# A change to a kernel

A Trainium2 kernel in Tile for eight cores. Each change is traced through the code before it is run; then its result is given, and at the end why.

## The inputs

From the reference program:

~~~python
D_MODEL = 1024
BATCH = 1
SEQ = 256
DEPTH = 1
DEC_BATCH = 1
DEC_SEQ = 2048
PAST_LEN = 256
GRID_W = 64
CONV_DIM = 512
CONV_WIDTH = 31
N_HEADS = 8
QK_NOPE = 64
QK_ROPE = 32
V_DIM = 64
Q_LORA = 256
KV_LORA = 128
N_EXPERTS = 16
EXPERT_FF = 512
EC_FACTOR = 2
ROPE_BASE = 10000.0
Q_BLOCK = 128
EPS = 1e-6
IN_SIZES = (2 * CONV_DIM, Q_LORA, KV_LORA, QK_ROPE, 2 * D_MODEL)
IN_COLS = sum(IN_SIZES)
IN_SPLITS = tuple(int(s) for s in np.cumsum(IN_SIZES)[:-1])
kernel_name = 'hybrid_conformer_mla_ec_moe_diffusion_step'
~~~

The reference program's inputs, by name, type and shape, before any split over the cores:

~~~text
x_prompt: bfloat16 [1, 256, 1024]
x_sample: bfloat16 [1, 2048, 1024]
cache_ckv: bfloat16 [1, 1, 256, 128]
cache_kpe: bfloat16 [1, 1, 256, 32]
c: bfloat16 [1, 1024]
c_ctx: bfloat16 [1024]
w_ada: bfloat16 [1, 1024, 6144]
b_ada: bfloat16 [1, 6144]
norm1: bfloat16 [1, 1024]
w_in: bfloat16 [1, 1024, 3488]
conv_dw: bfloat16 [1, 31, 512]
conv_dw_b: bfloat16 [1, 512]
conv_ln_g: bfloat16 [1, 512]
conv_ln_b: bfloat16 [1, 512]
w_conv_out: bfloat16 [1, 512, 1024]
q_norm: bfloat16 [1, 256]
w_qb: bfloat16 [1, 256, 768]
kv_norm: bfloat16 [1, 128]
w_kvb: bfloat16 [1, 128, 1024]
w_o_mla: bfloat16 [1, 512, 1024]
w_out: bfloat16 [1, 1024, 1024]
norm2: bfloat16 [1, 1024]
w_router: bfloat16 [1, 1024, 16]
w_e_gate: bfloat16 [1, 16, 1024, 512]
w_e_up: bfloat16 [1, 16, 1024, 512]
w_e_down: bfloat16 [1, 16, 512, 1024]
final_norm: bfloat16 [1024]
~~~

## The kernel

This version passes the check below. Parts that the changes do not touch are left out, as marked.

~~~python
import numpy as np
import ml_dtypes
import concourse.bass as bass
from concourse import mybir
F32 = mybir.dt.float32
F32R = mybir.dt.float32r
F16 = mybir.dt.float16
BF16 = mybir.dt.bfloat16
I32 = mybir.dt.int32
U32 = mybir.dt.uint32
AF = mybir.ActivationFunctionType
OP = mybir.AluOpType
AX = mybir.AxisListType
ALL = ("core_a", "core_b", "hbm")
GROUPS = [list(range(8))]
EPS = 1e-6
def input_shard_spec():
    return {
        "w_ada": (None, None, ALL),
        "b_ada": (None, ALL),
        "w_qb": (None, None, ALL),
        "w_kvb": (None, None, ALL),
        "w_e_gate": (None, ALL, None, None),
        "w_e_up": (None, ALL, None, None),
        "w_e_down": (None, ALL, None, None),
    }
def _tables():
    n, half = 2048, 16
    rows = n // 64
    r = np.repeat(np.arange(rows), 64).astype(np.float32)
    c = np.tile(np.arange(64), rows).astype(np.float32)
    fr = (10000.0 ** (-np.arange(0, half, 2, dtype=np.float32) / half)).astype(np.float32)
    ar, ac = r[:, None] * fr, c[:, None] * fr
    cos = np.concatenate([np.cos(ar), np.cos(ar), np.cos(ac), np.cos(ac)], 1).astype(np.float32)
    sin = np.concatenate([-np.sin(ar), np.sin(ar), -np.sin(ac), np.sin(ac)], 1).astype(np.float32)
    tok = np.concatenate([cos, sin], 1)
    return tok, np.ascontiguousarray(tok.T)
def kernel(tc, ins, outs, dbg=None):
    nc = tc.nc
    P = 128
# ... lines 41 to 64 left out
    NR = 4
# ... lines 66 to 69 left out
    caps = np.tile(np.array([256.0, 32.0], np.float32), (128, 1))
# ... lines 71 to 84 left out
    with es:
        const = es.enter_context(tc.tile_pool(name="const", bufs=1))
        dram = es.enter_context(tc.tile_pool(name="dram", bufs=1, space=bass.MemoryType.DRAM))
        ps = es.enter_context(tc.tile_pool(name="ps", bufs=4, space=bass.MemoryType.PSUM))
        wk = es.enter_context(tc.tile_pool(name="wk", bufs=2))
        arena = es.enter_context(tc.tile_pool(name="arena", bufs=1))
        def A(shape, dt, off, name):
            return arena.tile(shape, dt, name=name, offset=off)
        R2, R3, R4, R5, R6, R7, R8, R9, R10 = 55808, 88064, 103936, 112128, 122304, 135456, 144672, 149792, 157984
        def mmt(shape=None, dt=F32):
            return ps.tile(shape or [P, 512], dt, tag="mm", bufs=4, name="mmt")
        def dump(name, ap, eng=None):
            if dbg is not None and name in dbg:
                (eng or nc.sync).dma_start(dbg[name], ap)
        V, S, G, T = nc.vector, nc.scalar, nc.gpsimd, nc.tensor
        id32 = const.tile([P, P], F32, name="id32")
        id16 = const.tile([P, P], F16, name="id16")
        idbf = const.tile([P, P], BF16, name="idbf")
        vrows = const.tile([64, P], BF16, name="vrows")
# ... lines 104 to 108 left out
        wsrc = ins["w_ada"][0].rearrange("(k p) c -> p k c", p=P)
        wisrc = ins["w_in"][0].rearrange("(k p) c -> p k c", p=P)
        nc.sync.dma_start(vrows[0:8, :], ins["c"][0, :].rearrange("(k p) -> k p", p=P))
        nc.sync.dma_start(vrows[8:16, :], ins["c_ctx"][:].rearrange("(k p) -> k p", p=P))
        nc.scalar.dma_start(idbf[:], c_idbf[:, :])
        nc.sync.dma_start(vrows[16:24, :], ins["norm1"][0, :].rearrange("(k p) -> k p", p=P))
        nc.scalar.dma_start(vrows[24:30, :], ins["b_ada"][0, :].rearrange("(k p) -> k p", p=P))
        nc.gpsimd.dma_start(vrows[30:34, :], ins["conv_dw_b"][0, :].rearrange("(k p) -> k p", p=P))
        nc.gpsimd.dma_start(vrows[34:38, :], ins["conv_ln_g"][0, :].rearrange("(k p) -> k p", p=P))
        nc.gpsimd.dma_start(vrows[38:42, :], ins["conv_ln_b"][0, :].rearrange("(k p) -> k p", p=P))
        nc.gpsimd.dma_start(vrows[42:50, :], ins["norm2"][0, :].rearrange("(k p) -> k p", p=P))
        dwr = const.tile([31, 512], BF16, name="dwr")
        nc.gpsimd.dma_start(dwr[:], ins["conv_dw"][0])
        for k in range(0, 8, 2):
            (nc.sync if k % 4 == 0 else nc.scalar).dma_start(wada[:, k:k + 2, :], wsrc[:, k:k + 2, :])
        nc.sync.dma_start(xt[0:128, 1, :], x_s[0, bass.ds(pid * 256 + 66, 128), :])
        nc.sync.dma_start(xt[62:128, 0, :], x_s[0, bass.ds(pid * 256, 66), :])
        nc.sync.dma_start(xt[0:62, 2, :], x_s[0, bass.ds(pid * 256 + 194, 62), :])
        nc.sync.dma_start(xt[30:62, 0, :], x_p[0, bass.ds(pid * 32, 32), :])
        nc.sync.dma_start(xt[0:15, 0, :], x_p[0, bass.ds(left * 32 + 17, 15), :])
        nc.sync.dma_start(xt[15:30, 0, :], x_p[0, bass.ds(right * 32, 15), :])
        nc.sync.dma_start(xt[62:77, 2, :], x_s[0, bass.ds(left * 256 + 241, 15), :])
        nc.sync.dma_start(xt[77:92, 2, :], x_s[0, bass.ds(right * 256, 15), :])
        nc.sync.dma_start(id32[:], c_id32[:, :])
        nc.sync.dma_start(id16[:], c_id16[:, :])
        nc.sync.dma_start(winA[:, :, 1024:1440], wisrc[:, :, 1024:1440])
        qkg = const.tile([P, 384], BF16, name="qkg")
        nc.sync.dma_start(qkg[:, 0:256], ins["q_norm"][0:1, :].broadcast_to([P, 256]))
        nc.sync.dma_start(qkg[:, 256:384], ins["kv_norm"][0:1, :].broadcast_to([P, 128]))
        rtok = const.tile([P, 3, 64], F32, name="rtok")
        nc.sync.dma_start(rtok[:, 1:3, :], c_tok[bass.ds(pid * 256, 256), :].rearrange("(a p) f -> p a f", p=P))
        V.memset(rtok[:, 0, 0:32], 1.0)
        V.memset(rtok[:, 0, 32:64], 0.0)
        mask = const.tile([P, 2], F32, name="mask")
        nc.sync.dma_start(mask[:], c_msk[bass.ds(pid, 1), :, :].rearrange("o p t -> (o p) t"))
        wkv = const.tile([P, 128], BF16, name="wkv")
        nc.sync.dma_start(wkv[:], ins["w_kvb"][0])
        wqr = const.tile([P, 2, 96], BF16, name="wqr")
        nc.sync.dma_start(wqr[:], ins["w_qb"][0].rearrange("(k p) c -> p k c", p=P))
        cck = const.tile([P, 2, 128], BF16, name="cck")
        nc.sync.dma_start(cck[:], ins["cache_ckv"][0, 0].rearrange("(a p) f -> p a f", p=P))
        ckp = const.tile([P, 2, 32], BF16, name="ckp")
        nc.sync.dma_start(ckp[:], ins["cache_kpe"][0, 0].rearrange("(a p) f -> p a f", p=P))
        for h in range(2):
            nc.sync.dma_start(winA[:, :, 512 - 512 * h:1024 - 512 * h], wisrc[:, :, 512 - 512 * h:1024 - 512 * h])
        rfeat = A([P, 2048], F32, R9, "rfeat")
        nc.sync.dma_start(rfeat[64:128, :], c_feat[:, :])
        wco = A([P, 4, 1024], BF16, R4, "wco")
        for q4 in range(4):
            c0 = 1440 + q4 * 512
            nc.sync.dma_start(winG[:, :, c0 - 1440:c0 - 928], wisrc[:, :, c0:c0 + 512])
            if q4 == 1:
                nc.sync.dma_start(wco[:], ins["w_conv_out"][0].rearrange("(k p) c -> p k c", p=P))
        onesh = const.tile([P, P], F16, name="onesh")
        V.memset(onesh[:], 1.0 / 512)
        onesb = const.tile([P, P], BF16, name="onesb")
        V.memset(onesb[:], 1.0 / 512)
        epst = const.tile([P, 1], F32, name="epst")
        V.memset(epst[:], EPS)
        negh = const.tile([P, 4], F32, name="negh")
        V.memset(negh[:], -0.5)
        pv = mmt([P, 512], BF16)
        T.transpose(pv[:, 0:64], vrows[:], idbf[0:64, 0:64])
        vc = const.tile([P, 64], F32, name="vc")
        V.tensor_copy(vc[:], pv[:, 0:64])
        sg = wk.tile([P, 16], F32, name="sg")
        S.activation(sg[:], vc[:, 0:16], AF.Tanh, scale=0.5)
        sl = wk.tile([P, 16], F32, name="sl")
        V.scalar_tensor_tensor(sl[:], sg[:], 1.0, vc[:, 0:16], OP.add, OP.mult)
        V.tensor_scalar(sl[:], sl[:], 0.5, None, OP.mult)
        st = const.tile([P, 8, 4], F16, name="st")
        for w in range(2):
            V.tensor_copy(st[:, :, w], sl[:, w * 8:(w + 1) * 8])
            V.tensor_tensor(st[:, :, 2 + w], sl[:, w * 8:(w + 1) * 8], st[:, :, w], OP.subtract)
        pm = mmt([P, 512])
        for j in range(6):
            for k in range(8):
                T.matmul(pm[:, j * 4:j * 4 + 4], wada[:, k, j * 128:(j + 1) * 128], st[:, k, :], start=(k == 0), stop=(k == 7))
        mtmp = wk.tile([P, 6, 4], F32, name="mtmp")
        V.tensor_copy(mtmp[:].rearrange("p a b -> p (a b)"), pm[:, 0:24])
        mloc = const.tile([P, 6, 2], F32, name="mloc")
        V.tensor_tensor(mloc[:], mtmp[:, :, 0:2], mtmp[:, :, 2:4], OP.add)
        V.tensor_tensor(mloc[:], mloc[:], vc[:, 24:30].unsqueeze(2).to_broadcast([P, 6, 2]), OP.add)
        mall = const.tile([P, 8, 12], F32, name="mall")
        with tc.collective(replica_groups=GROUPS, shared_outs=[mall[:]], sems=1) as cc:
            (recv,) = cc.sems
            inc = cc.remote_dma_broadcast_einops(mall[:], mloc[:].rearrange("p a b -> p (a b)"), remote_sem=recv, repeat="R p f -> S p R f")
            cc.wait_inc(recv, inc, acquire=[mall[:]])
        ss = const.tile([P, 4], F32, name="ss")
        V.memset(ss[:], 1.0)
        rs = const.tile([P, 4], F32, name="rs")
        xT = A([P, 8, 348], F32, R2 + 18432, "xT")
        xs = [None] * 3
        for t in (1, 0, 2):
            n = 128 if t < 2 else 92
            junk = wk.tile([P, 1024], BF16, name="junk", bufs=1)
            S.activation(junk[0:n, :], xt[0:n, t, :], AF.Square, accum_out=ss[0:n, t:t + 1])
        G.tensor_scalar(rs[:], ss[:], 1.0 / 1024, EPS, OP.mult, OP.add)
        G.tensor_tensor(rs[:], rs[:], negh[:], OP.pow)
        for t in (1, 0, 2):
            n = 128 if t < 2 else 92
            xs[t] = A([P, 1024], F32, R2 + 6144 + t * 4096, f"xs{t}")
            V.tensor_scalar(xs[t][0:n, :], xt[0:n, t, :], rs[0:n, t:t + 1], None, OP.mult)
        for k in range(8):
            px = mmt()
            for t in range(3):
                n = 128 if t < 2 else 92
# ... lines 216 to 218 left out
        a1 = const.tile([P, 8, 2], F32, name="a1")
        V.scalar_tensor_tensor(a1[:], mv[:, 8:16, :], 1.0, vc[:, 16:24].unsqueeze(2).to_broadcast([P, 8, 2]), OP.add, OP.mult)
        sh1 = mv
        hh = A([P, 8, 348], F16, R5, "hh")
        hl = A([P, 8, 288], F16, R5 + 5568, "hl")
        for k in range(8):
            htmp = wk.tile([P, 288], F32, name="htmp")
# ... lines 226 to 230 left out
        for (a, m) in ((0, 0), (15, 1), (318, 0), (333, 1)):
            G.tensor_scalar(hh[:, :, a:a + 15], hh[:, :, a:a + 15], mask[:, m:m + 1], None, OP.mult)
        snd = A([P, 7, 288], F16, R10, "snd")
        G.memset(snd[:, 6, :], 0.0)
        TT = ((0, 32), (32, 128), (160, 128))
        kvout = const.tile([32, 160], BF16, name="kvout")
        qs = const.tile([P, 6], F32, name="qs")
        V.memset(qs[:], 1.0)
        qr = const.tile([P, 6], F32, name="qr")
        pqs = [ps.tile([P, 512], F32, tag=tg, bufs=2, name="pq") for tg in ("o", "o", "st")]
# ... lines 241 to 244 left out
        for t, (o, n) in enumerate(TT):
# ... lines 246 to 250 left out
            junk = wk.tile([P, 1024], BF16, name="junk", bufs=1)
# ... lines 252 to 254 left out
        for t, (o, n) in enumerate(TT):
# ... lines 256 to 264 left out
            ksw = wk.tile([P, 32], F32, name="ksw")
# ... lines 266 to 283 left out
            V.tensor_tensor(snd[96:128, 6, o:o + n], pt[0:32, 384:384 + n], snd[64:96, 6, o:o + n], OP.subtract)
        gat = A([P, 8, 7, 288], F16, R2, "gat")
        kvd = dram.tile([32, 8, 160], BF16, name="kvd")
        with tc.collective(replica_groups=GROUPS, shared_outs=[gat[:], kvd[:]], sems=2) as cc:
# ... lines 288 to 295 left out
        dwT = const.tile([P, 4, 32], BF16, name="dwT")
        V.tensor_scalar(dwT[:, :, 0:31], pdw[:, 0:128].rearrange("p (a b) -> p a b", a=4)[:, :, 0:31], 0.5, None, OP.mult)
        hgb = const.tile([P, 8], F32, name="hgb")
        V.tensor_scalar(hgb[:], vc[:, 34:42], 0.5, None, OP.mult)
        diags = []
        for ch in range(4):
            dg = A([P, 31, 128], BF16, (R3, R3 + 7936, R7, R3)[ch], f"diag{ch}")
            diags.append(dg)
            G.tensor_tensor(dg[:], idbf[:].unsqueeze(1).to_broadcast([P, 31, 128]), dwT[:, ch, 0:31].unsqueeze(2).to_broadcast([P, 31, 128]), OP.mult)
        vt = A([P, 4, 348], F16, R6, "vt")
        cv = A([P, 4, 288], F32, R6 + 2784, "cv")
        cvh = A([P, 4, 288], F16, R6 + 9696, "cvh")
        for ch in range(4):
            pb = mmt()
            for k in range(8):
                T.matmul(pb[:, 0:348], winA[:, k, 512 + ch * 128:640 + ch * 128], hh[:, k, :], start=(k == 0), stop=(k == 7))
            sgb = wk.tile([P, 348], F32, name="sgb", bufs=1)
# ... lines 313 to 318 left out
        def conv_taps():
            for ch in range(4):
                pc = ps.tile([P, 512], F32, tag="o", bufs=2, name="pc")
                for tap in range(31):
                    T.matmul(pc[:, 0:318], diags[ch][:, tap, :], vt[:, ch, tap:tap + 318], start=(tap == 0), stop=(tap == 30))
                    if tap % 4 == 3:
                        yield
                S.activation(cv[:, ch, 0:32], pc[:, 0:32], AF.Identity, bias=vc[:, 30 + ch:31 + ch])
                S.activation(cv[:, ch, 32:288], pc[:, 62:318], AF.Identity, bias=vc[:, 30 + ch:31 + ch])
                V.tensor_copy(cvh[:, ch, :], cv[:, ch, :])
                yield
        cs = A([P, 4, 288], F16, R6 + 9696, "cs")
        def conv_norm():
            pmu = mmt()
            for ch in range(4):
                T.matmul(pmu[:, 0:288], onesh[:], cvh[:, ch, :], start=(ch == 0), stop=(ch == 3))
            sqb = A([P, 4, 288], BF16, R6 + 7392, "sqb")
            V.tensor_tensor(cv[:], cv[:], pmu[:, 0:288].unsqueeze(1).to_broadcast([P, 4, 288]), OP.subtract)
            S.activation(sqb[:], cv[:], AF.Square)
            yield
            yield
            pva = mmt()
            for ch in range(4):
                T.matmul(pva[:, 0:288], onesb[:], sqb[:, ch, :], start=(ch == 0), stop=(ch == 3))
            lr = A([P, 288], F32, R6 + 12000, "lr")
            S.activation(lr[:], pva[:, 0:288], AF.Sqrt, bias=epst[:, 0:1])
            V.reciprocal(lr[:], lr[:])
            V.tensor_tensor(cv[:], cv[:], lr[:].unsqueeze(1).to_broadcast([P, 4, 288]), OP.mult)
            yield
            yield
            for ch in range(4):
                V.tensor_scalar(cv[:, ch, :], cv[:, ch, :], hgb[:, ch:ch + 1], hgb[:, 4 + ch:5 + ch], OP.mult, OP.add)
                S.activation(cs[:, ch, :], cv[:, ch, :], AF.Tanh)
                V.scalar_tensor_tensor(cs[:, ch, :], cs[:, ch, :], 1.0, cv[:, ch, :], OP.add, OP.mult)
            yield
        mrow = const.tile([P, 2, 48], F32, name="mrow")
        V.tensor_copy(mrow[:], mv.rearrange("p g w -> p w g"))
        t2 = wk.tile([P, 2, 8], F32, name="t2")
# ... lines 357 to 362 left out
        mr = const.tile([96, P], F32, name="mr")
        V.tensor_copy(mr[:], pr[0:96, 0:128])
        mr16 = const.tile([96, P], F16, name="mr16")
        V.tensor_copy(mr16[:], pr[0:96, 0:128])
        mdram = dram.tile([2, 48, P], F32, name="mdram")
        nc.sync.dma_start(mdram[:].rearrange("w g p -> (w g) p"), mr[:])
        mdram16 = dram.tile([2, 48, P], F16, name="mdram16")
        nc.sync.dma_start(mdram16[:].rearrange("w g p -> (w g) p"), mr16[:])
        wq = const.tile([P, 2, 128], BF16, name="wq")
# ... lines 372 to 374 left out
        KA = A([97, 2560], F32R, 0, "KA")
        QA = A([97, 2304], F32R, 10240, "QA")
        ckT = A([P, 256], BF16, 19456, "ckT")
        ckP = A([P, 2, 8, 32], F16, 19968, "ckP")
        VA = A([P, 20, 128], F16, R8, "VA")
        V.tensor_copy(KA[96:97, :], onesh[96:97, 0:1].to_broadcast([1, 2560]))
        V.tensor_scalar(KA[96:97, :], KA[96:97, :], 512.0, None, OP.mult)
        G.memset(VA[:, :, 64:128], 1.0)
        id32r = const.tile([P, P], F32R, name="id32r")
        V.tensor_copy(id32r[:], id32[:])
        one1 = const.tile([P, 1], F32, name="one1")
# ... lines 386 to 397 left out
        def cpr(h, a=0, n=256):
            return ckP[:, h, :, :].rearrange("p a b -> p (a b)")[:, a:a + n]
        QS = QA[:, 0:2048].rearrange("p (b r t) -> p r b t", b=4, r=8)
# ... lines 401 to 416 left out
        def build_q(m):
# ... lines 418 to 425 left out
            if m < 4:
                for r in range(2):
                    (S.copy if r else V.tensor_copy)(QS[0:64, 2 * m + r, :, :], pq[0:64, r * 256:r * 256 + 256].rearrange("p (b t) -> p b t", b=4))
                qm = wk.tile([P, 512], F32, name="qm", bufs=1)
# ... lines 430 to 435 left out
        def build_v(g):
# ... lines 437 to 448 left out
            V.tensor_copy(VA[:, g * 8:g * 8 + cnt, 0:64], pvv[:, 0:cnt * 64].rearrange("p (a b) -> p a b", a=cnt))
        cg = A([P, 8, 288], F16, R7, "cg")
        ga = A([P, 8, 288], F16, R7 + 4608, "ga")
        def gate(j):
            pg = mmt()
            for k in range(8):
                T.matmul(pg[:, 0:288], winG[:, k, j * 128:128 + j * 128], hh[:, k, 30:318], start=(k == 0), stop=(k == 7))
            S.activation((cg if j < 8 else ga)[:, j % 8, :], pg[:, 0:288], AF.Tanh, scale=0.5)
        def wco_unit(j):
            pg = mmt()
            for k in range(4):
                T.matmul(pg[:, 0:288], wco[:, k, j * 128:(j + 1) * 128], cs[:, k, :], start=(k == 0), stop=(k == 3))
            V.scalar_tensor_tensor(cg[:, j, :], cg[:, j, :], 1.0, pg[:, 0:288], OP.add, OP.mult)
        def kvq():
            for m in range(4):
                build_k(m)
                yield
                build_q(m)
                yield
            build_k(4)
            yield
            build_q(4)
            yield
            for m in range(3):
                build_v(m)
                yield
        def gates():
            for j in range(16):
                gate(j)
                yield
        def wcos():
            for j in range(8):
                wco_unit(j)
                yield
        def chain(*gens):
            for g in gens:
                yield from g
        def merge(*streams):
            live = [[g, n, 0] for g, n in streams]
            while live:
                st_ = min(live, key=lambda z: z[2] / z[1])
                try:
                    next(st_[0])
                    st_[2] += 1
                except StopIteration:
                    live.remove(st_)
        def view(t_, a, t):
            o, n = TT[t]
            return t_[:, a * o:a * o + a * n].rearrange("p (a f) -> p a f", a=a)
        def pass1(b):
            tiles = range(16, 18) if b == 4 else range(4 * b, 4 * b + 4)
            keysets = [(2304, 256)] if b == 4 else [(i * 512, 512 if i < 4 else 256) for i in range(5)]
            for z in tiles:
                mx = wk.tile([P, 5], F32, name="mx", bufs=3)
                for i, (k0, n) in enumerate(keysets):
                    p1 = mmt()
                    T.matmul(p1[:, 0:n], QA[0:96, z * 128:z * 128 + 128], KA[0:96, k0:k0 + n], start=True, stop=True)
                    V.tensor_reduce(mx[:, i:i + 1], p1[:, 0:n], AX.X, OP.max)
                    yield
                V.tensor_reduce(Z[:, z, 96:97], mx[:, 0:len(keysets)], AX.X, OP.max, negate=True)
            n = 128 * len(tiles)
            pz = mmt()
            for i, z in enumerate(tiles):
                T.matmul(pz[0:97, i * 128:(i + 1) * 128], Z[:, z, :], id16[:], start=True, stop=True)
            S.copy(QA[96:97, b * 512:b * 512 + n], pz[96:97, 0:n])
            yield
        def pass2(b, odst):
            chunks = range(18, 20) if b == 4 else range(18)
            n = 256 if b == 4 else 512
            po = ps.tile([P, 512], F32, tag="o", bufs=2, name="po")
            pend = []
            def pv(last):
                ch, pe, first = pend.pop(0)
                T.matmul(po[:, 0:n], VA[:, ch, :], pe[:, 0:n], start=first, stop=last)
            for i, ch in enumerate(chunks):
                pS = ps.tile([P, 512], F32, tag="st", bufs=2, name="pS")
                T.matmul(pS[:, 0:n], KA[:, ch * 128:(ch + 1) * 128], QA[:, b * 512:b * 512 + n], start=True, stop=True)
                pe = wk.tile([P, 512], F16, name="pe", bufs=4)
# ... lines 527 to 533 left out
            srow = wk.tile([65, 512], F32, name="srow", bufs=1)
# ... lines 535 to 539 left out
            rc4 = wk.tile([P, 4], F32, name="rc4")
            V.reciprocal(rc4[:, 0:nq], pr_[:, 0:nq])
            rrep = wk.tile([P, 4, 64], F32R, name="rrep", bufs=1)
            V.tensor_copy(rrep[:, 0:nq, :], rc4[:, 0:nq].unsqueeze(2).to_broadcast([P, nq, 64]))
            yield
            pb_ = mmt()
            for i in range(nq):
                T.matmul(pb_[0:64, i * 128:(i + 1) * 128], rrep[:, i, :], id32r[:], start=True, stop=True)
            rc = wk.tile([64, 512], F32, name="rc", bufs=1)
# ... lines 549 to 551 left out
        def exchange_o(t):
            src, dst = view(osb, 8, t), view(oal, 8, t)
            with tc.collective(replica_groups=GROUPS, shared_outs=[dst], sems=1) as cc:
                (s0,) = cc.sems
                inc = cc.remote_dma_broadcast_einops(dst, src, remote_sem=s0, rearrange="R p S f -> S p R f")
                cc.wait_inc(s0, inc, acquire=[dst])
        def tail(t):
            o, n = TT[t]
            w = 1 if t == 0 else 0
            o8, o4 = view(oal, 8, t), view(oap, 4, t)
            o8 = o8.rearrange("p (k two) f -> p two k f", two=2)
            V.tensor_copy(o4[0:64], o8[:, 0])
            V.tensor_copy(o4[64:128], o8[:, 1])
            for g in range(2):
# ... lines 566 to 569 left out
                aog = wk.tile([P, 4, 128], F32, name="aog", bufs=1)
                p3 = pa[:].rearrange("p (b c) -> p b c", b=4)[:, :, 0:n]
                V.scalar_tensor_tensor(aog[:, :, 0:n], ga[:, 4 * g:4 * g + 4, o:o + n], 1.0, p3, OP.add, OP.mult)
                V.tensor_tensor(mix[:, 4 * g:4 * g + 4, o:o + n], aog[:, :, 0:n], cg[:, 4 * g:4 * g + 4, o:o + n], OP.add)
                yield
            for hf in range(2):
                po = mmt()
                for k in range(8):
                    T.matmul(po[0:n, :], mix[:, k, o:o + n], wout[:, k, hf * 512:(hf + 1) * 512], start=(k == 0), stop=(k == 7))
                c = slice(hf * 512, (hf + 1) * 512)
                V.tensor_tensor(x2[0:n, t, c], po[0:n, :], rowv["g1", w][0:n, c], OP.mult)
                (G if hf == 0 else V).tensor_tensor(x2[0:n, t, c], x2[0:n, t, c], xm[0:n, t, c], OP.add)
                yield
            junk = wk.tile([P, 1024], BF16, name="junk", bufs=1)
            S.activation(junk[0:n, :], x2[0:n, t, :], AF.Square, accum_out=s2[0:n, t:t + 1])
            G.tensor_scalar(r2[0:n, t:t + 1], s2[0:n, t:t + 1], 1.0 / 1024, EPS, OP.mult, OP.add)
            G.tensor_tensor(r2[0:n, t:t + 1], r2[0:n, t:t + 1], negh[0:n, 0:1], OP.pow)
            h2 = A([P, 1024], F32, 47616, f"h2_{t}")
            for hf in range(2):
                c = slice(hf * 512, (hf + 1) * 512)
                V.scalar_tensor_tensor(h2[0:n, c], x2[0:n, t, c], r2[0:n, t:t + 1], rowv["A2", w][0:n, c], OP.mult, OP.mult)
                (G if hf == 0 else V).tensor_tensor(h2[0:n, c], h2[0:n, c], rowv["B2", w][0:n, c], OP.add)
            h2b = wk.tile([P, 1024], BF16, name="h2b", tag="b2k")
            S.copy(h2b[0:n, :], h2[0:n, :])
            nc.sync.dma_start(h2d_in[t][:, :], h2b[0:n, :])
            h2T = A([P, 8, 128], F32, 47616 + 4096, f"h2T{t}")
            for g in (1, 0):
                ph = mmt()
                for b in range(4):
                    T.transpose(ph[:, b * 128:b * 128 + n], h2[0:n, (g * 4 + b) * 128:(g * 4 + b + 1) * 128], id32[0:n, 0:n])
                p3 = ph[:].rearrange("p (b c) -> p b c", b=4)[:, :, 0:n]
                (S.copy if g else V.tensor_copy)(h2T[:, g * 4:g * 4 + 4, 0:n], p3)
                yield
            pl = mmt()
            for k in (4, 5, 6, 7, 0, 1, 2, 3):
                T.matmul(pl[0:n, 0:16], h2T[:, k, 0:n], wr32[:, k, :], start=(k == 4), stop=(k == 3))
            yield
            nm = wk.tile([P, 2], F32, name="nm")
            V.tensor_reduce(nm[0:n, 0:1], pl[0:n, 0:16], AX.X, OP.max, negate=True)
            ex = wk.tile([P, 16], F32, name="ex")
            S.activation(ex[0:n, :], pl[0:n, 0:16], AF.Exp, bias=nm[0:n, 0:1], accum_out=nm[0:n, 1:2])
            V.reciprocal(nm[0:n, 1:2], nm[0:n, 1:2])
            V.tensor_scalar(ex[0:n, :], ex[0:n, :], nm[0:n, 1:2], None, OP.mult)
            ex3 = wk.tile([P, 16, 3], BF16, name="ex3")
            for i in range(3):
                V.tensor_copy(ex3[0:n, :, i], ex[0:n, :])
                if i < 2:
                    V.tensor_tensor(ex[0:n, :], ex[0:n, :], ex3[0:n, :, i], OP.subtract)
            yield
            pt = mmt([P, 1024], BF16)
            T.transpose(pt[0:48, 0:n], ex3[0:n, :, :].rearrange("p a b -> p (a b)"), idbf[0:n, 0:n])
            V.tensor_copy(affT[:, o:o + n], pt[0:48, 0:n])
            yield
        def gather_h2(t):
            n = TT[t][1]
            dst = h2d[HB[t]:HB[t] + 8 * n, :]
            with tc.collective(replica_groups=GROUPS, shared_outs=[dst], sems=1) as cc:
                (s0,) = cc.sems
                inc = cc.remote_dma_broadcast_einops(dst, h2d_in[t][:, :], remote_sem=s0, repeat="R t d -> S (R t) d")
                cc.wait_inc(s0, inc, acquire=[dst])
        def ov(t, b):
            return view(osb, 8, t) if t == 0 else view(osb, 8, t)[:, :, (b % 2) * 64:(b % 2) * 64 + 64]
        def run(g):
            for _ in g:
                pass
        def rest(t):
            yield from tail(t)
            gather_h2(t)
            yield
        taps = conv_taps()
        for _ in range(17):
            next(taps)
        merge((taps, 17), (kvq(), 13))
        Z = A([P, 18, 97], F16, R3 + 12288, "Z")
        G.memset(Z[:], 0.0)
        merge((chain(conv_norm(), gates(), wcos()), 29), (chain(pass1(4), pass1(0)), 24))
        lp = es.enter_context(tc.tile_pool(name="lp", bufs=1))
        wo = A([P, 4, 1024], BF16, R2, "wo")
        nc.sync.dma_start(wo[:], ins["w_o_mla"][0].rearrange("(k p) c -> p k c", p=P))
        wout = A([P, 8, 1024], BF16, R2 + 8192, "wout")
        nc.sync.dma_start(wout[:], ins["w_out"][0].rearrange("(k p) c -> p k c", p=P))
        xm = A([P, 3, 1024], BF16, R2 + 24576, "xm")
        nc.sync.dma_start(xm[0:32, 0, :], x_p[0, bass.ds(pid * 32, 32), :])
        nc.sync.dma_start(xm[:, 1:3, :], x_s[0, bass.ds(pid * 256, 256), :].rearrange("(a p) f -> p a f", p=P))
        wr = lp.tile([P, 8, 16], BF16, name="wr")
        nc.sync.dma_start(wr[:], ins["w_router"][0].rearrange("(k p) c -> p k c", p=P))
        wr32 = lp.tile([P, 8, 16], F32, name="wr32")
        G.tensor_copy(wr32[:], wr[:])
        rowv = {}
        for (nm, g0, dt, off) in (("g1", 16, F16, R4 + 16384), ("A2", 32, F32, R4), ("B2", 24, F32, R4 + 8192), ("g2", 40, F16, R4 + 20480)):
            for w in range(2):
                sz = 4096 if dt == F32 else 2048
                rt_ = A([P, 1024], dt, off + w * sz, f"{nm}{w}")
                rowv[nm, w] = rt_
                src = (mdram if dt == F32 else mdram16)[w:w + 1, g0:g0 + 8, :].rearrange("w g p -> w (g p)")
                nc.sync.dma_start(rt_[:], src.broadcast_to([P, 1024]))
        triT = lp.tile([P, 384], BF16, name="triT")
        nc.sync.dma_start(triT[:], c_tri[:, :])
        selT = lp.tile([P, 256], F32, name="selT")
        nc.sync.dma_start(selT[:], c_sel[:, :])
        bselT = lp.tile([6, 130], BF16, name="bselT")
        nc.sync.dma_start(bselT[:], c_bsel[:, :])
        pstT = lp.tile([P, NR], I32, name="pstT")
        nc.sync.dma_start(pstT[:], c_pst[:, :])
        capT = lp.tile([P, 2], F32, name="capT")
        nc.sync.dma_start(capT[:], c_caps[:, :])
        payT = lp.tile([P, 18, 2, 4], F16, name="payT")
        payS = lp.tile([P, 18, 2], F16, name="payS")
        nc.sync.dma_start(payS[:].rearrange("p a b -> p (a b)"), c_pay[:, :])
        for e in range(2):
            G.tensor_copy(payT[:, :, e, 0:2], payS[:])
        iot = lp.tile([P, 256], F16, name="iot")
        G.iota(iot[:], [[1, 256]], base=0, channel_multiplier=0, allow_small_or_imprecise_dtypes=True)
        part = dram.tile([2304, 1024], BF16, name="part")
        zt = A([P, 1024], BF16, R6 + 10816, "zt")
        G.memset(zt[:], 0.0)
        nc.sync.dma_start(part[:].rearrange("(a p) d -> p a d", p=P), zt[:].unsqueeze(1).to_broadcast([P, 18, 1024]))
        we = []
        def load_w(e, which):
            off = ((23040, 31232, 39424), (47616, 0, 8192))[e][which]
            nm = ("w_e_gate", "w_e_up", "w_e_down")[which]
            t_ = A([P, 8, 512] if which < 2 else [P, 4, 1024], BF16, off, f"we{e}{which}")
            nc.sync.dma_start(t_[:], ins[nm][0, e].rearrange("(k p) c -> p k c", p=P))
            return t_
        we.append([load_w(0, i) for i in range(3)])
        fnb = A([P, 1024], BF16, R6 + 10816, "fnb")
        nc.sync.dma_start(fnb[:], ins["final_norm"][:].unsqueeze(0).broadcast_to([P, 1024]))
        osb = A([64, 8 * 288], F16, R9, "osb")
        oal = A([64, 8 * 288], F16, R9 + 4608, "oal")
        oap = A([P, 4 * 288], F16, R9 + 9216, "oap")
        mix = A([P, 8, 288], F16, R4 + 24576, "mix")
        x2 = A([P, 3, 1024], F32, R3, "x2")
        s2 = lp.tile([P, 4], F32, name="s2")
        V.memset(s2[:], 1.0)
        r2 = lp.tile([P, 4], F32, name="r2")
        h2d_in = [dram.tile([n, 1024], BF16, name=f"h2d_in{t}") for t, (o, n) in enumerate(TT)]
        h2d = dram.tile([2304, 1024], BF16, name="h2d")
        HB = (0, 256, 1280)
        affT = lp.tile([48, 288], BF16, name="affT")
        merge((chain(pass2(4, ov(0, 4)), pass2(0, ov(1, 0))), 26), (pass1(1), 21))
        exchange_o(0)
        merge((pass2(1, ov(1, 1)), 21), (pass1(2), 21))
        exchange_o(1)
        merge((pass2(2, ov(2, 2)), 21), (pass1(3), 21), (rest(0), 12))
        merge((pass2(3, ov(2, 3)), 21), (rest(1), 12))
        exchange_o(2)
        run(tail(2))
        we.append([load_w(1, i) for i in range(3)])
        nc.sync.dma_start(outs[2][0, 0].rearrange("(r t) f -> t r f", r=8), kvd[:, :, 0:128])
        nc.sync.dma_start(outs[3][0, 0].rearrange("(r t) f -> t r f", r=8), kvd[:, :, 128:160])
        dump("x2", x2[:])
        af = lp.tile([6, 8, 288], BF16, name="af")
        with tc.collective(replica_groups=GROUPS, shared_outs=[af[:], h2d[HB[2]:2304, :]], sems=2) as cc:
            s0, s1 = cc.sems
            i0 = cc.remote_dma_broadcast_einops(af[:], affT[:], remote_sem=s0, rearrange="R (S a) f -> S a R f")
            i1 = cc.remote_dma_broadcast_einops(h2d[HB[2]:2304, :], h2d_in[2][:, :], remote_sem=s1, repeat="R t d -> S (R t) d")
            cc.wait_inc(s0, i0, acquire=[af[:]])
            cc.wait_inc(s1, i1, acquire=[h2d[HB[2]:2304, :]])
        afb = A([P, 8, 288], F32, R2, "afb")
        for r in range(8):
            pb = mmt()
            T.matmul(pb[:, 0:288], bselT[:, 0:128], af[:, r, :], start=True, stop=True)
            (V.tensor_copy if r % 2 else S.copy)(afb[:, r, :], pb[:, 0:288])
        pk = mmt()
        afp = lp.tile([6, 256], BF16, name="afp")
        G.tensor_copy(afp[:].rearrange("p (r t) -> p r t", r=8), af[:, :, 0:32])
        for ch in range(18):
            if ch < 16:
                src = af[:, ch // 2, 32 + (ch % 2) * 128:160 + (ch % 2) * 128]
            else:
                src = afp[:, (ch - 16) * 128:(ch - 15) * 128]
            T.matmul(pk[:, ch * 2:ch * 2 + 2], src, bselT[:, 128:130], start=True, stop=True)
        afk = lp.tile([P, 18, 2], F32, name="afk")
        V.tensor_copy(afk[:].rearrange("p a b -> p (a b)"), pk[:, 0:36])
        lo = lp.tile([P, 2], I32, name="lo")
        V.memset(lo[:], 0)
        cj = A([P, 8, 256], BF16, R2 + 25600, "cj")
        for i in range(NR):
            th = wk.tile([P, 2], I32, name="th")
            V.tensor_tensor(th[:], lo[:], pstT[:, i:i + 1].to_broadcast([P, 2]), OP.add)
            thf = th[:].bitcast(F32)
            cnt = wk.tile([P, 2], F32, name="cnt")
            V.tensor_scalar(cj[:], afb[:, :, 32:288], thf[:, 0:1], None, OP.is_ge, OP.add, accum_out=cnt[:, 0:1])
            V.tensor_scalar(cj[:, :, 0:32], afb[:, :, 0:32], thf[:, 1:2], None, OP.is_ge, OP.add, accum_out=cnt[:, 1:2])
            se = wk.tile([P, 2], BF16, name="se")
# ... lines 755 to 757 left out
            dl = wk.tile([P, 2], I32, name="dl")
# ... lines 759 to 763 left out
        thr = lp.tile([P, 2, 2], F32, name="thr")
        V.tensor_copy(thr[:].rearrange("p a b -> p (a b)"), pth[:, 0:4])
        mk = lp.tile([P, 18, 2], BF16, name="mk")
        V.tensor_tensor(mk[:, 0:16, :], afk[:, 0:16, :], thr[:, :, 0].unsqueeze(1).to_broadcast([P, 16, 2]), OP.is_ge)
        V.tensor_tensor(mk[:, 16:18, :], afk[:, 16:18, :], thr[:, :, 1].unsqueeze(1).to_broadcast([P, 2, 2]), OP.is_ge)
        exc = lp.tile([P, 18, 2], BF16, name="exc")
        V.memset(exc[:], 0.0)
        ca = wk.tile([P, 16, 2], F32, name="ca")
        V.tensor_copy(ca[:], mk[:, 0:16, :])
        for sft in (1, 2, 4, 8):
            cb = wk.tile([P, 16, 2], F32, name="cb")
            V.tensor_copy(cb[:, 0:sft, :], ca[:, 0:sft, :])
            V.tensor_tensor(cb[:, sft:16, :], ca[:, sft:16, :], ca[:, 0:16 - sft, :], OP.add)
            ca = cb
        V.tensor_copy(exc[:, 1:16, :], ca[:, 0:15, :])
        V.tensor_copy(exc[:, 17, :], mk[:, 16, :])
        pp = mmt()
        T.matmul(pp[:, 0:36], triT[:, 0:128], mk[:].rearrange("p a b -> p (a b)"), start=True, stop=False)
        T.matmul(pp[:, 0:36], triT[:, 128:256], exc[:].rearrange("p a b -> p (a b)"), start=False, stop=True)
        pos = lp.tile([P, 18, 2], F32, name="pos")
        pf = pos[:].rearrange("p a b -> p (a b)")
        V.tensor_scalar(pf, pp[:, 0:36], 1.0, None, OP.add)
        V.tensor_tensor(pos[:], pos[:], mk[:], OP.mult)
        V.tensor_scalar(pf, pf, -1.0, None, OP.add)
        V.tensor_copy(payT[:, :, :, 2], afk[:])
        V.tensor_tensor(payT[:, :, :, 3], afk[:], payT[:, :, :, 2], OP.subtract)
        pidx = mmt()
        for e in range(2):
            oh = A([P, 16, 256], F16, R2 + 9216 + e * 8192, f"oh{e}")
            for ch in range(16):
                V.tensor_scalar(oh[:, ch, :], iot[:], pos[:, ch, e:e + 1], None, OP.is_equal)
            for hf in range(2):
                g = e * 2 + hf
                for ch in range(16):
                    T.matmul(pidx[:, g * 4:g * 4 + 4], oh[:, ch, hf * 128:(hf + 1) * 128], payT[:, ch, e, :], start=(ch == 0), stop=(ch == 15))
        pidx2 = mmt()
        for e in range(2):
            ohp = lp.tile([P, 2, 32], F16, name="ohp", tag=f"ohp{e}")
            for ch in range(2):
                V.tensor_scalar(ohp[:, ch, :], iot[:, 0:32], pos[:, 16 + ch, e:e + 1], None, OP.is_equal)
            for ch in range(2):
                T.matmul(pidx2[0:32, e * 4:e * 4 + 4], ohp[:, ch, :], payT[:, 16 + ch, e, :], start=(ch == 0), stop=(ch == 1))
        ix = lp.tile([P, 6, 4], F32, name="ix")
        V.memset(ix[:], 0.0)
        V.tensor_copy(ix[:, 0:4, :].rearrange("p a b -> p (a b)"), pidx[:, 0:16])
        V.tensor_copy(ix[0:32, 4:6, :].rearrange("p a b -> p (a b)"), pidx2[0:32, 0:8])
        idx = lp.tile([P, 6], I32, name="idx")
        V.scalar_tensor_tensor(idx[:], ix[:, :, 0], 64.0, ix[:, :, 1], OP.mult, OP.add)
        val = lp.tile([P, 6], F32, name="val")
        V.tensor_tensor(val[:], ix[:, :, 2], ix[:, :, 3], OP.add)
        dump("idx", idx[:])
        dump("val", val[:])
        for e in range(2):
            wg_, wu_, wd_ = we[e]
            xgT = A([P, 8, 288], BF16, R7 + e * 4608, f"xgT{e}")
            groups = [(2 * e, 128, 0), (2 * e + 1, 128, 128), (4 + e, 32, 256)]
            for (g, n, c0) in groups:
                xg = A([P, 1024], BF16, R9 + g * 2048, f"xg{g}")
                nc.gpsimd.indirect_dma_start(out=xg[0:n, :], out_offset=None, in_=h2d[:], in_offset=bass.IndirectOffsetOnAxis(ap=idx[0:n, g:g + 1].bitcast(U32), axis=0))
                for hb in range(2):
                    px = mmt([P, 1024], BF16)
                    for b in range(4):
                        T.transpose(px[:, b * 128:b * 128 + n], xg[0:n, (hb * 4 + b) * 128:(hb * 4 + b + 1) * 128], idbf[0:n, 0:n])
                    p3 = px[:, 0:512].rearrange("p (b c) -> p b c", b=4)[:, :, 0:n]
                    (V.tensor_copy if hb else S.copy)(xgT[:, hb * 4:hb * 4 + 4, c0:c0 + n], p3)
            ac = A([P, 4, 288], BF16, R8 + e * 2304, f"ac{e}")
            for j in range(4):
                pg = mmt()
                pu = mmt()
                for k in range(8):
                    T.matmul(pg[:, 0:288], wg_[:, k, j * 128:(j + 1) * 128], xgT[:, k, :], start=(k == 0), stop=(k == 7))
                for k in range(8):
                    T.matmul(pu[:, 0:288], wu_[:, k, j * 128:(j + 1) * 128], xgT[:, k, :], start=(k == 0), stop=(k == 7))
                sl_ = wk.tile([P, 288], F32, name="sl_")
                S.activation(sl_[:], pg[:, 0:288], AF.Silu)
                V.tensor_tensor(ac[:, j, :], sl_[:], pu[:, 0:288], OP.mult)
            for (g, n, c0) in groups:
                ysb = A([P, 1024], BF16, R4 + g * 2048, f"ysb{g}")
                for hf in range(2):
                    py = mmt()
                    for k in range(4):
                        T.matmul(py[0:n, :], ac[:, k, c0:c0 + n], wd_[:, k, hf * 512:(hf + 1) * 512], start=(k == 0), stop=(k == 3))
                    if hf:
                        V.tensor_scalar(ysb[0:n, 512:1024], py[0:n, :], val[0:n, g:g + 1], None, OP.mult)
                    else:
                        S.activation(ysb[0:n, 0:512], py[0:n, :], AF.Copy, scale=val[0:n, g:g + 1])
                nc.gpsimd.indirect_dma_start(out=part[:], out_offset=bass.IndirectOffsetOnAxis(ap=idx[0:n, g:g + 1].bitcast(U32), axis=0), in_=ysb[0:n, :], in_offset=None, compute_op=(OP.add if e == 1 else OP.bypass))
        s3 = lp.tile([P, 6], F32, name="s3")
        ORD = (1, 2, 0)
        recv = [A([P, 8, 1024], BF16, (65536, 16384, 32768)[t], f"recv{t}") for t in range(3)]
        ye = [A([P, 8, 1024], BF16, (R7, 49152, 0)[t], f"ye{t}") for t in range(3)]
        nn = [TT[t][1] for t in range(3)]
        shared = [recv[t][0:nn[t]] for t in ORD] + [ye[t][0:nn[t]] for t in ORD]
        with tc.collective(replica_groups=GROUPS, shared_outs=shared, sems=6) as cc:
            inc = [None] * 6
            for t in ORD:
                src = part[HB[t]:HB[t] + 8 * nn[t], :]
                inc[t] = cc.remote_dma_broadcast_einops(recv[t][0:nn[t]], src, remote_sem=cc.sems[t], rearrange="R (S t) d -> S t R d")
            for t in ORD:
                o, n = TT[t]
                w = 1 if t == 0 else 0
                cc.wait_inc(cc.sems[t], inc[t], acquire=[recv[t][0:n]])
                tm = A([P, 1024], F32, (R4 + 24576, R9 + 2048, R9 + 6144)[t], f"tm{t}")
                yo = A([P, 1024], BF16, (81920, R4 + 12288, R4 + 14336)[t], f"yo{t}")
                junk = wk.tile([P, 1024], BF16, name="junk", bufs=1)
                for hf in range(2):
                    c = slice(hf * 512, (hf + 1) * 512)
                    pc = mmt()
                    for r in range(8):
                        T.matmul(pc[0:n, :], idbf[0:n, 0:n], recv[t][0:n, r, c], start=(r == 0), stop=(r == 7))
                    V.tensor_tensor(tm[0:n, c], pc[0:n, :], rowv["g2", w][0:n, c], OP.mult)
                    V.tensor_tensor(tm[0:n, c], tm[0:n, c], x2[0:n, t, c], OP.add)
                    S.activation(junk[0:n, c], tm[0:n, c], AF.Square, accum_out=s3[0:n, 2 * t + hf:2 * t + hf + 1])
                rr = wk.tile([P, 1], F32, name="rr")
                V.tensor_tensor(rr[0:n, :], s3[0:n, 2 * t:2 * t + 1], s3[0:n, 2 * t + 1:2 * t + 2], OP.add)
                S.activation(rr[0:n, :], rr[0:n, :], AF.Sqrt, scale=1.0 / 1024, bias=epst[0:n, 0:1])
                V.reciprocal(rr[0:n, :], rr[0:n, :])
                V.tensor_tensor(tm[0:n, 0:512], tm[0:n, 0:512], fnb[0:n, 0:512], OP.mult)
                S.activation(yo[0:n, 0:512], tm[0:n, 0:512], AF.Copy, scale=rr[0:n, 0:1])
                V.scalar_tensor_tensor(yo[0:n, 512:1024], tm[0:n, 512:1024], rr[0:n, 0:1], fnb[0:n, 512:1024], OP.mult, OP.mult)
                inc[3 + t] = cc.remote_dma_broadcast_einops(ye[t][0:n], yo[0:n, :], remote_sem=cc.sems[3 + t], repeat="R t d -> S t R d")
            for t in ORD:
                cc.wait_inc(cc.sems[3 + t], inc[3 + t], acquire=[ye[t][0:nn[t]]])
                if t == 0:
                    nc.sync.dma_start(outs[0][0].rearrange("(r t) d -> t r d", r=8), ye[0][0:32])
                else:
                    dst = outs[1][0].rearrange("(r t) d -> t r d", r=8)[(t - 1) * 128:t * 128]
                    nc.sync.dma_start(dst[:, 0:4], ye[t][:, 0:4])
                    nc.scalar.dma_start(dst[:, 4:8], ye[t][:, 4:8])
~~~

## The check

Each version is built for the chip and then run in the instruction-level simulator with its race detector on. The run must end, and the outputs must be finite and agree with the reference within bounds. A version can fail by a data race, a semaphore race, a deadlock, NaN or inf, wrong values, a read of memory that it has not written, or a refusal by the build. The simulator fills memory that was never written with NaN and refuses most reads of bytes that still belong to an earlier tile. Tile gives a tile its slot at its first write; tiles of one tag take their slots in the order in which the code first writes them, while other ready work may be reordered; a deadlock over slots is found when the kernel is built. The race detector takes semaphore waits and drains, with what follows from them, as order. Queue order serves between TensorE's matmuls and transposes, except in the row-tile case below; on another engine it does not order a compute instruction's write after an earlier compute instruction's read, whatever the distance. It also counts as data races, when nothing orders them, two engines on one PSUM bank and 32-partition quadrant, reads included; two matmuls from different row tiles of one tiling mode into one bank and quadrant; and two Pool instructions in which different Q7 cores both read or both write the same 16 partitions, the cores being counted from each operand's start partition. A wait on an engine's compute instruction covers its earlier compute instructions. Most reads of SBUF or PSUM bytes last written under another tensor's name are refused, padding included.

## Change 1, to the kernel above

~~~diff
--- before.py
+++ after.py
@@ -159,6 +159,10 @@
             nc.sync.dma_start(winG[:, :, c0 - 1440:c0 - 928], wisrc[:, :, c0:c0 + 512])
             if q4 == 1:
                 nc.sync.dma_start(wco[:], ins["w_conv_out"][0].rearrange("(k p) c -> p k c", p=P))
+        part = dram.tile([2304, 1024], BF16, name="part")
+        zt = const.tile([P, 512], BF16, name="zt")
+        V.memset(zt[:], 0.0)
+        nc.sync.dma_start(part[:].rearrange("(p a) (b d) -> p (a b) d", p=P, b=2), zt[:].unsqueeze(1).to_broadcast([P, 36, 512]))
         onesh = const.tile([P, P], F16, name="onesh")
         V.memset(onesh[:], 1.0 / 512)
         onesb = const.tile([P, P], BF16, name="onesb")
@@ -640,9 +644,6 @@
         for _ in range(17):
             next(taps)
         merge((taps, 17), (kvq(), 13))
-        Z = A([P, 18, 97], F16, R3 + 12288, "Z")
-        G.memset(Z[:], 0.0)
-        merge((chain(conv_norm(), gates(), wcos()), 29), (chain(pass1(4), pass1(0)), 24))
         lp = es.enter_context(tc.tile_pool(name="lp", bufs=1))
         wo = A([P, 4, 1024], BF16, R2, "wo")
         nc.sync.dma_start(wo[:], ins["w_o_mla"][0].rearrange("(k p) c -> p k c", p=P))
@@ -656,7 +657,7 @@
         wr32 = lp.tile([P, 8, 16], F32, name="wr32")
         G.tensor_copy(wr32[:], wr[:])
         rowv = {}
-        for (nm, g0, dt, off) in (("g1", 16, F16, R4 + 16384), ("A2", 32, F32, R4), ("B2", 24, F32, R4 + 8192), ("g2", 40, F16, R4 + 20480)):
+        for (nm, g0, dt, off) in (("g1", 16, F16, R3 + 8192), ("A2", 32, F32, R9), ("B2", 24, F32, R3), ("g2", 40, F16, R9 + 8192)):
             for w in range(2):
                 sz = 4096 if dt == F32 else 2048
                 rt_ = A([P, 1024], dt, off + w * sz, f"{nm}{w}")
@@ -680,10 +681,9 @@
             G.tensor_copy(payT[:, :, e, 0:2], payS[:])
         iot = lp.tile([P, 256], F16, name="iot")
         G.iota(iot[:], [[1, 256]], base=0, channel_multiplier=0, allow_small_or_imprecise_dtypes=True)
-        part = dram.tile([2304, 1024], BF16, name="part")
-        zt = A([P, 1024], BF16, R6 + 10816, "zt")
-        G.memset(zt[:], 0.0)
-        nc.sync.dma_start(part[:].rearrange("(a p) d -> p a d", p=P), zt[:].unsqueeze(1).to_broadcast([P, 18, 1024]))
+        Z = A([P, 18, 97], F16, R3 + 12288, "Z")
+        G.memset(Z[:], 0.0)
+        merge((chain(conv_norm(), gates(), wcos()), 29), (chain(pass1(4), pass1(0)), 24))
         we = []
         def load_w(e, which):
             off = ((23040, 31232, 39424), (47616, 0, 8192))[e][which]
@@ -692,13 +692,13 @@
             nc.sync.dma_start(t_[:], ins[nm][0, e].rearrange("(k p) c -> p k c", p=P))
             return t_
         we.append([load_w(0, i) for i in range(3)])
-        fnb = A([P, 1024], BF16, R6 + 10816, "fnb")
+        fnb = A([P, 1024], BF16, R4 + 28416, "fnb")
         nc.sync.dma_start(fnb[:], ins["final_norm"][:].unsqueeze(0).broadcast_to([P, 1024]))
-        osb = A([64, 8 * 288], F16, R9, "osb")
-        oal = A([64, 8 * 288], F16, R9 + 4608, "oal")
-        oap = A([P, 4 * 288], F16, R9 + 9216, "oap")
-        mix = A([P, 8, 288], F16, R4 + 24576, "mix")
-        x2 = A([P, 3, 1024], F32, R3, "x2")
+        osb = A([64, 8 * 288], F16, R4 + 12288, "osb")
+        oal = A([64, 8 * 288], F16, R4 + 16896, "oal")
+        oap = A([P, 4 * 288], F16, R4 + 21504, "oap")
+        mix = A([P, 8, 288], F16, R4 + 23808, "mix")
+        x2 = A([P, 3, 1024], F32, R4, "x2")
         s2 = lp.tile([P, 4], F32, name="s2")
         V.memset(s2[:], 1.0)
         r2 = lp.tile([P, 4], F32, name="r2")
@@ -818,7 +818,7 @@
             xgT = A([P, 8, 288], BF16, R7 + e * 4608, f"xgT{e}")
             groups = [(2 * e, 128, 0), (2 * e + 1, 128, 128), (4 + e, 32, 256)]
             for (g, n, c0) in groups:
-                xg = A([P, 1024], BF16, R9 + g * 2048, f"xg{g}")
+                xg = A([P, 1024], BF16, R4 + 12288 + g * 2048, f"xg{g}")
                 nc.gpsimd.indirect_dma_start(out=xg[0:n, :], out_offset=None, in_=h2d[:], in_offset=bass.IndirectOffsetOnAxis(ap=idx[0:n, g:g + 1].bitcast(U32), axis=0))
                 for hb in range(2):
                     px = mmt([P, 1024], BF16)
@@ -838,7 +838,7 @@
                 S.activation(sl_[:], pg[:, 0:288], AF.Silu)
                 V.tensor_tensor(ac[:, j, :], sl_[:], pu[:, 0:288], OP.mult)
             for (g, n, c0) in groups:
-                ysb = A([P, 1024], BF16, R4 + g * 2048, f"ysb{g}")
+                ysb = A([P, 1024], BF16, R3 + g * 2048, f"ysb{g}")
                 for hf in range(2):
                     py = mmt()
                     for k in range(4):
@@ -863,8 +863,8 @@
                 o, n = TT[t]
                 w = 1 if t == 0 else 0
                 cc.wait_inc(cc.sems[t], inc[t], acquire=[recv[t][0:n]])
-                tm = A([P, 1024], F32, (R4 + 24576, R9 + 2048, R9 + 6144)[t], f"tm{t}")
-                yo = A([P, 1024], BF16, (81920, R4 + 12288, R4 + 14336)[t], f"yo{t}")
+                tm = A([P, 1024], F32, (R3, R9, R9 + 4096)[t], f"tm{t}")
+                yo = A([P, 1024], BF16, (81920, R3 + 4096, R3 + 6144)[t], f"yo{t}")
                 junk = wk.tile([P, 1024], BF16, name="junk", bufs=1)
                 for hf in range(2):
                     c = slice(hf * 512, (hf + 1) * 512)
~~~

### Trace

**Step 1. The hunks in order.**
- `part` (DRAM) and a const `zt` of [P, 512] are made early. A vector memset and one sync DMA zero `part`.
- `Z`, its memset and the merge of `conv_norm`, `gates`, `wcos` with `pass1(4)`, `pass1(0)` leave their old place.
- `rowv` moves: g1 to R3+8192, A2 to R9, B2 to R3, g2 to R9+8192.
- `Z` and the merge return after `iot`. The old `part`/`zt` block goes.
- `fnb`, `osb`, `oal`, `oap`, `mix` and `x2` move into R4 and upward.
- `xg` moves to R4+12288, `ysb` to R3.
- `tm` becomes (R3, R9, R9+4096). `yo` becomes (81920, R3+4096, R3+6144).

**Step 2. Does the early zeroing cover `part`?** `"(p a) (b d) -> p (a b) d"` with p=128 gives a=18, and b=2 gives d=512. Partition p covers rows 18p to 18p+17, as 36 runs of 512. The step from b=0 to b=1 is 512 and from a to a+1 is 1024, so a and b merge into one step of 512. 128·36·512 = 2304·1024, so every element is named once. The source is `zt[:].unsqueeze(1).to_broadcast([P, 36, 512])`; the Trainium skill lets a DMA source repeat. `V.memset(zt[:], 0.0)` precedes it under the same name. The scatter into `part` comes far later as a tracked write. `zt` adds 1 KiB to const; the arena's printed top stays at 162080 (old `xg5`: R9+12288; new g2: R9+12288), so the growth is small.

**Step 3. Do the loads now issued before the merge land on bytes that the merge still reads?**
- `wo` is 55808..64000, `wout` 64000..80384, `xm` 80384..86528, all inside `gat` (55808..88064). The printed merge generators read `cvh`, `cv`, `winG`, `hh`, `wco`, `cs`, `QA`, `KA` and `Z`, never `gat`. Left-out lines of the kvq builders may read it, and kvq is drained by `merge((taps, 17), (kvq(), 13))`.
- B2 is R3..R3+8192 and g1 is R3+8192..R3+12288. These overlie diag0, diag1 and diag3. The taps stream, which reads them, is drained in the same merge.
- `Z` is 18·97·2 = 3492 bytes from R3+12288, to R3+15780. It begins where g1 ends and stays below R4 (R3+15872).
- A2 is R9..R9+8192, over `rfeat`, which no printed line reads in the moved merge. g2 is R10..R10+4096, over `snd`, whose printed use precedes the `gat` collective.

So those tiles can be released without waiting on the moved merge.

**Step 4. Does anything in the merge need a later object?** `pass1` uses `Z`, assigned just above it, and memset by `G.memset(Z[:], 0.0)`. `gates` and `wcos` use `winG`, `hh`, `wco`, `cg`, `ga`, all made earlier. The rowv source `mdram`/`mdram16` is written before by `nc.sync.dma_start(mdram...)`. Loop names such as `w`, `src`, `nm` are not read inside the generators. `we` loads at 23040 still follow the merge. This move holds.

**Step 5. The R4 block after the merge.** `x2` is R4..R4+12288, `osb` to 16896, `oal` to 21504, `oap` to 23808, `mix` to 28416, `fnb` to 30464. R7 is R4+31520, so `cg` is untouched, and the six are disjoint. Beneath lie `wco`, `hh`, `hl`, `vt`, `cv`, `sqb`, `cvh`/`cs` and `lr`, whose printed readers end with the merge. `fnb` at R6+10048..12096 overlies `cs` and `lr`; its DMA is written after the merge and can wait for them. `xg` g=0 is R4+12288..14336 and g=5 ends at R4+24576. It crosses `osb`, `oal`, `oap` and the head of `mix`, whose last readers are in `tail(2)`, but not `x2` or `fnb`, which are needed to the end. That region is clean.

**Step 6. `ysb` at R3.** g=0 starts at R3 and g=5 ends at R3+12288, over B2 and g1. Their last reads are `rowv["B2", w]` and `rowv["g1", w]` in `tail(2)`, before the expert loop. In the final block `tm0` (R3..R3+4096) lies on ysb0 and ysb1, `yo1` on ysb2, `yo2` on ysb3. The scatters read those before `part` is sent, so they end.

**Step 7. `tm1` and `tm2` against what is live in the final collective.** Live are the six shared buffers and g2, `x2`, `fnb`.
- recv: 65536..81920, 16384..32768, 32768..49152.
- ye1: 49152..65536. ye2: 0..16384.
- ye0: R7 = 135456, size 8·1024·2 = 16384, so 135456..151840.
- tm2: R9+4096 = 153888..157984, which ends exactly where g2 starts.
- tm1: R9 = 149792..153888.

Is 149792..151840 shared by `tm1` and `ye0`? Yes, 2048 bytes in each partition. Before, tm1 began at R9+2048 = 151840, exactly ye0's end; g2's new place pushed both tm tiles down by 2048. On partitions 0 to 31 the overlap is real data: `ye[0][0:32]`, the tail of slot r=7.

**Step 8. Could the lifetimes still be disjoint?** `shared = [...] + [ye[t][0:nn[t]] for t in ORD]` goes into `tc.collective(..., shared_outs=shared, sems=6)`. Peers write into `ye0` on their own schedule, so the block must own it from entry. `ye0` is last read by `nc.sync.dma_start(outs[0][0]..., ye[0][0:32])` after `wait_inc(cc.sems[3], ...)`. `tm1` is first written between them, in the first trip of `for t in ORD` (t=1), by `V.tensor_tensor(tm[0:n, c], pc[0:n, :], rowv["g2", w]...)`. So tm1's first write needs bytes that ye0 releases only after that output DMA.

**Step 9. Can ye0 be released without tm1?** The output DMA waits on sems[3], raised by the broadcast of `yo0`, made in the third trip (t=0). That trip writes `junk`, tag bufs=1, in its Square activation; `yo0` needs `s3` from that activation. Tiles of a tag are first written in code order, so junk for t=0 follows junk for t=2, which follows junk for t=1. The first write of junk for t=1 is `S.activation(junk[0:n, c], tm[0:n, c], AF.Square, ...)`, which reads `tm1`. The circle is: tm1 waits for ye0's release; the release waits for yo0; yo0 waits for junk at t=0; that waits for junk at t=1; that waits for tm1. Reordering cannot undo it.

**Step 10. Weighing.** The early loads, the R4 block and `ysb` hold on the printed lines. One fault stands, present on every schedule: `tm1` is laid over the last 2 KiB of `ye0`, which the open collective holds. It should surface as a slot cycle when the kernel is built. The remaining doubt is whether the builder takes `ye0` at block entry or only at the yo0 broadcast. In the latter case the local order could pass, or a peer's early write would race. The forecast is a deadlock.

Verdict before the run: it deadlocks (chance of passing: 12 in 100).

### Result

The version deadlocked.

~~~text
concourse.bass_interp.DeadlockException: Deadlock detected!
Tile tm1_3020 (needed by I-3032, InstTensorTensor from kernel.py::874) is waiting for a slot of tag 'offset=149792 bytes=4096 bufs=1 align_bytes=32' of pool 'arena' (bufs=1); live tiles on the bytes of that tag's free slots: ye0_3011.
If tiles on the same bytes must be live at the same time, give one of them other bytes, for example with offset= or a larger ring window.
Core 0, ins I-3033, InstTensorTensor from kernel.py::875 deadlocked waiting for instruction I-3032, InstTensorTensor from kernel.py::874 to complete in instruction I-3033
Core 0, ins I-3034, InstActivation from kernel.py::876 deadlocked waiting for instruction I-3033, InstTensorTensor from kernel.py::875 to complete in instruction I-3034
Core 0, ins I-3045, InstTensorTensor from kernel.py::875 deadlocked waiting for instruction I-3044, InstTensorTensor from kernel.py::874 to complete in instruction I-3045
Core 0, ins I-3046, InstActivation from kernel.py::876 deadlocked waiting for instruction I-3045, InstTensorTensor from kernel.py::875 to complete in instruction I-3046
Core 0, ins I-3048, InstTensorTensor from kernel.py::878 deadlocked waiting for instruction I-3046, InstActivation from kernel.py::876 to complete in instruction I-3048
Core 0, ins I-3048, InstTensorTensor from kernel.py::878 deadlocked waiting for instruction I-3034, InstActivation from kernel.py::876 to complete in instruction I-3048
Core 0, ins I-3049, InstActivation from kernel.py::879 deadlocked waiting for instruction I-3048, InstTensorTensor from kernel.py::878 to complete in instruction I-3049
Core 0, ins I-3050, InstReciprocal from kernel.py::880 deadlocked waiting for instruction I-3049, InstActivation from kernel.py::879 to complete in instruction I-3050
Core 0, ins I-3051, InstTensorTensor from kernel.py::881 deadlocked waiting for instruction I-3033, InstTensorTensor from kernel.py::875 to complete in instruction I-3051
[cut]
~~~

## Why change 1 failed

Another version passed the same check. Against the failing version:

~~~diff
--- before.py
+++ after.py
@@ -692,7 +692,7 @@
             nc.sync.dma_start(t_[:], ins[nm][0, e].rearrange("(k p) c -> p k c", p=P))
             return t_
         we.append([load_w(0, i) for i in range(3)])
-        fnb = A([P, 1024], BF16, R4 + 28416, "fnb")
+        fnb = A([P, 1024], BF16, R4 + 28672, "fnb")
         nc.sync.dma_start(fnb[:], ins["final_norm"][:].unsqueeze(0).broadcast_to([P, 1024]))
         osb = A([64, 8 * 288], F16, R4 + 12288, "osb")
         oal = A([64, 8 * 288], F16, R4 + 16896, "oal")
@@ -851,7 +851,7 @@
         s3 = lp.tile([P, 6], F32, name="s3")
         ORD = (1, 2, 0)
         recv = [A([P, 8, 1024], BF16, (65536, 16384, 32768)[t], f"recv{t}") for t in range(3)]
-        ye = [A([P, 8, 1024], BF16, (R7, 49152, 0)[t], f"ye{t}") for t in range(3)]
+        ye = [A([P, 8, 1024], BF16, (R4 + 12288, 49152, 0)[t], f"ye{t}") for t in range(3)]
         nn = [TT[t][1] for t in range(3)]
         shared = [recv[t][0:nn[t]] for t in ORD] + [ye[t][0:nn[t]] for t in ORD]
         with tc.collective(replica_groups=GROUPS, shared_outs=shared, sems=6) as cc:
~~~

The deciding rule, from the message and the code: a tile's first write needs its bytes free, and `ye0` holds some of `tm1`'s. With R7 = 135456, `ye0` spans 135456..151840. The change moves `tm1` from R9+2048 = 151840, exactly `ye0`'s end, to R9 = 149792. They now share 149792..151840, 2048 bytes per partition. The message names the pair: `tm1_3020` (needed by I-3032) waits while `ye0_3011` is live.

`ye0` belongs to `shared_outs` and is last read by the DMA to `outs[0]`. `wait_inc` on `cc.sems[3]` executes nothing itself; it makes that later read of `ye0` wait for the count that the broadcasts of `yo0` raise. I-3032 comes in the first trip, t=1; `yo0` comes in the third. The likely link, which the cut message does not print, is `junk` (bufs=1): its tiles are first written in code order, and the t=1 Square reads `tm1`. So `yo0` cannot precede `tm1`, and `ye0` cannot be released before `yo0`.

The repair's `ye` line puts `ye0` at R4+12288, that is 116224..132608, off `tm1`. The old `fnb` at 132352 would overlap it by 256 bytes, so the `fnb` line moves that to 132608. Together they cure the overlap.

On a chip. The build stops while the instructions are being ordered, so no program exists and nothing reaches a chip.

The trace in hindsight. The forecast was right, and step 7 decided it: `ye0` and `tm1` share 149792..151840. Steps 8 and 9 give the circle. The result settles step 10's doubt: `ye0` was already live when `tm1` needed its bytes, before any `yo0` broadcast.

False in step 7: "the tail of slot r=7"; 135456 + 7·2048 = 149792, so the overlap is the whole of slot r=7.

False in step 5: "whose last readers are in tail(2)" includes `osb`, but its last printed reader is the send in `exchange_o(2)`, before `tail(2)`.

The `junk` link in step 9 is not in the printed message. Step 3 rested on left-out lines for `gat` and `rfeat`.

To carry over. When scratch tiles at fixed offsets move, compute their byte ranges against every receive buffer listed in a still-open collective, and follow whether that buffer's release needs a result computed from the scratch tile.
